# A change to a kernel

A Trainium2 kernel in raw Bass. Each change is traced through the code before it is run; then its result is given, and at the end why.

## The inputs

From the reference program:

~~~python
D_MODEL = 1024
BATCH = 1
SEQ = 256
DEPTH = 1
CTX_LEN = 256
GRID_W = 64
D_CONV = 1024
CONV_W = 3
N_Q_HEADS = 8
N_KV_HEADS = 2
HEAD_DIM = 128
GROUP = N_Q_HEADS // N_KV_HEADS
ROPE_THETA = 10000.0
D_FF = 2816
Q_BLOCK = 128
EPS = 1e-6
N_MOD = 9
Q_W = N_Q_HEADS * HEAD_DIM
KV_W = N_KV_HEADS * HEAD_DIM
PIECE_WIDTHS = (D_CONV, D_CONV, D_CONV, Q_W, KV_W, KV_W, 2 * D_MODEL)
D_IN = int(sum(PIECE_WIDTHS))
SPLITS = tuple(int(s) for s in np.cumsum(PIECE_WIDTHS)[:-1])
DEPTH_2 = 2
CHUNK = 64
A_HEADS = 4
A_WIDTH = D_MODEL
A_HEAD_DIM = A_WIDTH // A_HEADS
CONV_WIDTH = 4
B_HEADS = 8
B_WIDTH = D_MODEL
B_HEAD_DIM = B_WIDTH // B_HEADS
SB_BLOCK = 128
POOL_WINDOWS = (2, 4, 8, 16)
C_GROUPS = len(POOL_WINDOWS)
C_WIDTH = 2 * D_MODEL
C_GROUP_DIM = C_WIDTH // C_GROUPS
N_EVEN = (DEPTH_2 + 1) // 2
N_ODD = DEPTH_2 // 2
EVEN_SPLITS = [A_WIDTH] * 5 + [A_HEADS] * 2 + [B_WIDTH] * 4
EVEN_IN = sum(EVEN_SPLITS)
EVEN_OUT = A_WIDTH + B_WIDTH
ODD_IN = 2 * C_WIDTH
def setup_inputs(seed=0):
    out = dict(first_inputs(seed))
    for name, value in second_inputs(seed + 1).items():
        if name != "x":
            out[name + "_2"] = value
    return out
def setup_inputs(seed=0):
    import zlib
    import numpy as np
    out = dict(_drawn_inputs(seed))
    spreads = {}
    factors = {'q_norm_g': 8.0,
     'k_norm_g': 8.0,
     'post_norm_g_2': 2.909,
     'bias_i_2': 64.0,
     'head_norm_g_2': 4.2}
    for name, (base, spread) in spreads.items():
        noise = np.random.default_rng([zlib.crc32(name.encode()), seed]).standard_normal(out[name].shape)
        drawn = base * np.exp(spread * noise) if base else spread * noise
        out[name] = __import__('jax').numpy.asarray(drawn.astype(out[name].dtype))
    for name, factor in factors.items():
        out[name] = (out[name] * factor).astype(out[name].dtype)
    return out
~~~

## The kernel

This version passes the check below. Parts that the changes do not touch are left out, as marked.

~~~python
from contextlib import ExitStack
from dataclasses import dataclass, field
import numpy as np
import concourse.bass as bass
from concourse import mybir
F32 = mybir.dt.float32
F32R = mybir.dt.float32r
ALU = mybir.AluOpType
ACT = mybir.ActivationFunctionType
AX = mybir.AxisListType.X
D = 1024
T = 256
DFF = 2816
EPS = 1e-6
NEG = -1e30
WR = 6
SR = 4
LOOK = 3
NS = 6
LANES = 3
VEC = {}
# ... lines 22 to 25 left out
    VEC[_name] = (_at, _at + _n)
    _at += _n
NVEC = _at
CON = {}
_at = 0
for _name, _n in (("id", 128), ("one", 128), ("eps", 1), ("ee", 1), ("hot", 16), ("gat", 2), ("cnt", 26), ("perm", 128),
# ... lines 32 to 34 left out
    if _name == "cnt":
        EARLY = _at
NCON = _at
def constants():
# ... lines 39 to 58 left out
    row = (t // 64).astype(np.float32)[None, :] * inv[:, None]
# ... lines 60 to 75 left out
class Gemm:
    kind: str
    i: int
    g: int
    w: object
    r0: int
    nk: int
    c0: int
    cols: tuple
    turned: bool
    first: bool
    tiles: list = field(default_factory=list)
@dataclass
class Step:
# ... lines 90 to 94 left out
    k0: int = 0
    nk: int = 0
    chunk: int = 0
    load: int = 0
# ... lines 99 to 104 stand in the diff
        self.w = w
        self.seq, self.loads, self.chunks = [], [], []
        self.tile_end, self.tile_free, self.chunk_end = [], [], []
        self.count, self.marks, self.nsplit = {}, 0, 0
        self.bank_free, self.uses = {}, 0
        self.back, self.turn = [], 0
        self.mods = []
        self.stat, self.nb_free, self.roots = {}, None, {}
# ... lines 113 to 118 left out
    def up(self, name, n=1):
        self.count[name] = self.count.get(name, 0) + n
        return name, self.count[name]
    def at(self, name):
        return self.count.get(name, 0)
    def step(self, kind, **kw):
        s = Step(kind, **kw)
        self.seq.append(s)
        return s
    def bank(self, freed):
        b = 4 + self.uses % 3
        self.uses += 1
        before = self.bank_free.get(b)
        self.bank_free[b] = freed
        return b, before
    def load(self, src, nk, freed):
        self.loads.append((src, nk, freed))
        return len(self.loads) - 1
# ... lines 137 to 149 left out
    def call(self, fn, *args):
        self.prog.append(lambda: fn(*args))
    def split_to(self, n):
        while self.nsplit < len(self.chunks) and self.chunks[self.nsplit][0] <= n:
            self.step("split", chunk=self.nsplit)
            self.nsplit += 1
# ... lines 156 to 159 left out
    def gemm(self, kind, i, wt, r0, nk, c0, cols, turned=True, g=0, first=False, norm=False):
        n_tiles = 2 if turned else (cols[1] - cols[0]) // 128
        gm = Gemm(kind, i, g, wt, r0, nk, c0, cols, turned, first)
        k, parts = 0, []
        while k < nk:
            m = min(4, nk - k)
            src = wt[r0 + k * 128:r0 + (k + m) * 128, c0:c0 + 256].rearrange("(t p) c -> p t c", p=128)
            parts.append((k, m, self.chunk(src, m)))
            k += m
        def run():
            base = len(self.tile_end)
# ... lines 171 to 174 left out
            for k0, m, j in parts:
# ... lines 176 to 179 left out
                last = k0 + m == nk
# ... lines 181 to 198 left out
        for _ in range(2 if nk > 8 else 1):
            if self.mods:
                self.mod_part(*self.mods.pop(0))
    def chunk(self, src, m):
        j = len(self.chunks)
        n = self.load(src, m, [("wh", j + 1), ("wl", j + 1)])
        self.chunks.append((n, m))
        self.chunk_end.append(0)
        return j
    def mod_list(self, gs):
        for g in gs:
# ... lines 210 to 216 stand in the diff
        n = self.mod_load(g, k)
        def run():
            self.split_to(n + LOOK)
# ... lines 220 to 294 stand in the diff
            m = min(4, nk - k)
            src = wt[r0 + k * 128:r0 + (k + m) * 128, c0:c0 + 256].rearrange("(t p) c -> p t c", p=128)
            parts.append((k, m, self.chunk(src, m)))
            k += m
        def run():
            self.step("scales", a=1, b=4)
            n = self.chunks[parts[-1][2]][0]
            for v, cols in ((0, (256, 512)), (1, (0, 256))):
                gm = Gemm("fx1", 6, 12, wt, r0, nk, c0, cols, True, False)
                base = len(self.tile_end)
                gm.tiles = [base, base + 1]
                for _ in gm.tiles:
                    self.tile_end.append(0)
                    self.tile_free.append(self.up("xu1"))
                for i, (k0, m, j) in enumerate(parts):
                    last = k0 + m == nk
                    if v == 0:
                        self.split_to(n + 1)
# ... lines 313 to 319 stand in the diff
                            self.tile_end[t] = self.marks
# ... lines 321 to 326 stand in the diff
            self.split_to(n + 3)
        self.prog.append(run)
    def context_norm(self, i):
        if i == 1:
# ... lines 331 to 333 left out
        self.nb_free = self.up("sr")
        self.roots[name] = self.nb_free[1]
        return self.nb_free[1]
    def stats(self, name, pooled=True):
        self.stat[name] = (self.at("sq"), self.at("pa"), self.at("on"), self.nb_free)
        self.up("sq", 10 if name == "s2" else 8)
        if pooled:
            self.up("pa", 5)
# ... lines 342 to 373 stand in the diff
        for i in range(4):
            self.gemm("q", i, WIN, 0, 8, 3072 + 256 * i, LAT, first=i == 0)
            if i == 0:
                self.call(self.root, "n2", 1)
                self.call(lambda: self.step("os", a=1))
# ... lines 379 to 410 left out
        WAB = w["w_in_ab_2"]
        parts = []
        for c in range(2):
            src = WAB[c * 512:c * 512 + 512, 5120:5248].rearrange("(t p) c -> p t c", p=128)
# ... lines 415 to 457 left out
    def norm(self, n, scale=0, row=0):
# ... lines 459 to 587 left out
        for _ in range(5):
# ... lines 589 to 593 left out
    def stick(self, g):
# ... lines 595 to 597 left out
        for _ in range(3):
# ... lines 599 to 602 left out
        for _ in range(3):
            yield
        b, f = self.bank(self.up("k3"))
        b2, f2 = self.bank(self.up("k3"))
        self.step("k2", a=g, bank=b, free=f, bank2=b2, free2=f2)
        self.ready.update((("z", 2 * g), ("z", 2 * g + 1)))
        yield
def build_program(nc, w, out):
# ... lines 611 to 617 stand in the diff
                 "ezt eze sqe ske sve szt sze m1 m1p m1t m2 m2p m3 m3p m4 m4p md1 md2 mhh m5 m5s m5p m5r m6 zh zl "
                 "k1 k1p k1a k1l k1m k2 k2p k2e k3 k3p p0e p1e pst pm ope opc ph pl oze ome rh rl dv pvz")
        S = {n: ctx.enter_context(nc.semaphore(f"s_{n}")) for n in names.split()}
        SW = [ctx.enter_context(nc.semaphore(f"s_w{i}")) for i in range(WR)]
        SI = [ctx.enter_context(nc.semaphore(f"s_in{i}")) for i in range(7)]
        def sbuf(st, name, shape, dt=F32):
            return st.enter_context(nc.sbuf_tensor(name, shape, dt))
        V = sbuf(ctx, "V", [128, NVEC])
        C = sbuf(ctx, "C", [128, NCON])
        X = sbuf(ctx, "X", [128, 8, 512])
        W = sbuf(ctx, "W", [128, WR, 4, 256])
# ... lines 629 to 631 left out
        XH = sbuf(ctx, "XH", [128, 8, 512], F32R)
        XL = sbuf(ctx, "XL", [128, 8, 512], F32R)
        sbuf(ctx, "PAD1", [128, 16])
        TS = sbuf(ctx, "TS", [128, NS, 512])
        SQ = sbuf(ctx, "SQ", [128, 3, 512])
        RS = sbuf(ctx, "RS", [128, 2, 512])
        MOD = sbuf(ctx, "MOD", [128, 72, 2])
        AM = sbuf(ctx, "AM", [128, 3, 2, 8])
        GM = sbuf(ctx, "GM", [128, 2, 2, 8])
        SC = sbuf(ctx, "SC", [128, 16])
        RT = AM[:, 2, 1, 0:4]
        AC0 = sbuf(ctx, "AC0", [128, 4, 256])
        P = ctx.enter_context(nc.psum_tensor("P", [128, 8, 512], F32))
        NB = P[:, 7, :]
# ... lines 646 to 652 stand in the diff
            AC1 = sbuf(st, "AC1", [128, 4, 256])
            JK = sbuf(st, "JK", [128, 4, 256])
        with ExitStack() as st:
# ... lines 656 to 661 left out
            VV = sbuf(st, "VV", [128, 4, T])
            MC = sbuf(st, "MC", [128, 8, T])
            U = sbuf(st, "U", [128, 2, T + 2])
            PT = sbuf(st, "PT", [128, 2, 4, T])
# ... lines 666 to 669 left out
        with ExitStack() as st:
            sbuf(st, "PAD6", [128, 80])
            ZH, ZL = sbuf(st, "ZH", [128, 16, T], F32R), sbuf(st, "ZL", [128, 16, T], F32R)
            G = sbuf(st, "G", [4, 6, 384])
            AT = sbuf(st, "AT", [128, 2, 4])
            CV = sbuf(st, "CV", [128, 3, T + 3])
            E = {n: sbuf(st, f"E{n}", [128, 2, 2, T]) for n in "qkvoz"}
            EW = sbuf(st, "EW", [128, 2, 384])
# ... lines 678 to 684 left out
        ES = AC0[:, :, :].rearrange("p a b -> p (a b)")
        def vec(name, i=0, n=1):
            return V[:, VEC[name][0] + i:VEC[name][0] + i + n]
        def con(name, a=0, b=None, rows=128):
            s, e = CON[name]
            return C[0:rows, s + a:(e if b is None else s + b)]
        def mod(i, k, v):
            return MOD[:, 8 * i + k, v:v + 1]
        def parts(j):
            n, m = plan.chunks[j]
            cols = plan.loads[n][0].shape[2]
# ... lines 696 to 704 left out
        def rows_of(s):
            return MC[0:4, 7, :] if s == 2 else RS[0:4, 1, T * s:T * s + T]
        def head(s, i):
            if s < 2:
# ... lines 709 to 732 stand in the diff
                sp.dma_start(out[k * 128:k * 128 + 128, :], X[:, k, 256:512]).then_inc(S["out"], 16)
            sp.wait_ge(S["out"], 16 * 8)
        @block.tensor
        def _(pe):
            def ones(name, i):
                sq0, pa0, on0, nb = stat[name]
                n = WIDE[name]
                if name == "s6":
                    slot, parts_ = i % 3, 8
                    pe.wait_ge(S["sq"], sq0 + i + 1)
                else:
                    slot, parts_ = (0, 2, 1)[i], 3
                    if i == 0:
                        pe.wait_ge(S["pa"], pa0 + 5)
# ... lines 747 to 750 left out
                pe.matmul(NB[:, 0:n], con("one"), SQ[:, slot, 0:n], start=i == 0, stop=i == parts_ - 1) \
                    .then_inc(S["on"], 1)
            def chunk(s):
# ... lines 754 to 758 left out
                    xh, xl = MOVING.get(kind, (XH, XL))
                _, h, l = parts(s.chunk)
                pe.wait_ge(S["wl"], s.chunk + 1)
# ... lines 762 to 767 stand in the diff
                    if kk == 0 and t >= 4:
# ... lines 769 to 775 stand in the diff
                        elif kind in ("fx1", "fx2"):
                            pe.wait_ge(S["hl" + kind[2]], gm.g + kk + 1)
                        elif kind == "om":
# ... lines 779 to 782 left out
                    if gm.turned:
# ... lines 784 to 787 left out
                        mm = pe.matmul(o, l[:, k, c], xh[:, kk, a:b], start=False, stop=kk == gm.nk - 1)
                    else:
# ... lines 790 to 793 left out
                        mm = pe.matmul(o, xl[:, kk, c], h[:, k, :], start=False, stop=kk == gm.nk - 1)
                    if kk == gm.nk - 1 or (k == s.nk - 1 and j == len(gm.tiles) - 1):
                        mm.then_inc(S["g"], 1)
                    if kk == gm.nk - 1 and kind in SUMS and (kind[:2] != "fx" or gm.g == 12):
                        m = gm.i + j if kind[:2] == "fx" else 2 * gm.i + j
                        if m >= 6:
                            ones(SUMS[kind], m - 6)
# ... lines 801 to 808 stand in the diff
                    pe.wait_ge(S[s.free[0]], s.free[1])
                if s.kind == "ck":
# ... lines 811 to 828 stand in the diff
                        n = s.load + r
                        pe.wait_ge(SW[n % WR], 16 * (n // WR + 1))
                        for k in range(4):
                            mm = pe.matmul(ps[32 * k:32 * k + 32, 0:256], SCP[:, 4 * r + k, :], W[:, n % WR, k, :],
# ... lines 833 to 843 stand in the diff
                    c = slice(256 - 256 * s.a, 512 - 256 * s.a)
                    for i, slot in enumerate((0, 2, 1)):
                        if i:
                            pe.wait_ge(S["sq"], sq0 + 6 + 2 * s.a + i)
                        else:
                            pe.wait_ge(S["pa"], pa0 + 5)
                            pe.wait_ge(S[nb[0]], nb[1])
                        pe.matmul(NB[:, c], con("one"), SQ[:, slot, c], start=i == 0, stop=i == 2).then_inc(S["on"], 1)
# ... lines 852 to 896 left out
                elif s.kind == "turn":
                    pe.wait_ge(S["ap"], s.a + 1)
                    for c in range(4):
                        mm = pe.transpose(ps[:, c * 128:c * 128 + 128], TS[:, s.a % 3, c * 128:c * 128 + 128], con("id"))
# ... lines 901 to 999 left out
        def _(pool):
            for name in ("s2", "s3", "s4", "s5", "s7"):
                sq0, pa0, _, _ = stat[name]
# ... lines 1003 to 1010 left out
        def _(act):
            own = 0
            def square(name, k, *srcs):
                sq0, pa0, on0, _ = stat[name]
# ... lines 1015 to 1017 left out
                else:
                    slot = 0 if k == 0 else 1 + (k - 1) % 2
                    if k >= 3:
                        act.wait_ge(S["pa"], pa0 + k - 2)
                    elif on0:
                        act.wait_ge(S["on"], on0)
# ... lines 1024 to 1027 left out
                c = 0
                for src, scale in srcs:
                    n = src.shape[1]
                    sq = act.activation(SQ[:, slot, c:c + n], src, ACT.Square, scale=scale)
# ... lines 1032 to 1038 stand in the diff
                h = XH[:, k, a:b]
                act.wait_ge(S["nt"], NORMED[n] + q + 1)
                if shift is None:
                    act.activation(h, TS[:, q % NS, 0:T], ACT.Copy).then_inc(S["nh"], 1)
                else:
                    act.activation(h, TS[:, q % NS, 0:T], ACT.Identity, bias=shift).then_inc(S["nh"], 1)
            def evict(s):
# ... lines 1046 to 1050 left out
                for j, t in enumerate(gm.tiles):
# ... lines 1052 to 1169 left out
                    elif kind == "op":
# ... lines 1171 to 1174 left out
                        act.activation(PV[:, 3 * (c % 2), 16:16 + T], ps, ACT.Copy).then_inc(S["ope"], 1)
                    elif kind == "oz":
                        if g:
                            act.wait_ge(S["ome"], 4 * (g - 1) + k + 1)
                        act.activation(OZ[:, k, :], ps, ACT.Silu).then_inc(S["oze"], 1)
                    elif kind == "om":
                        c = 4 * g + k
# ... lines 1182 to 1192 stand in the diff
                    n, _ = plan.chunks[s.chunk]
                    a, h, _ = parts(s.chunk)
                    act.wait_ge(SW[n % WR], 16 * (n // WR + 1))
                    if s.chunk >= SR:
                        act.wait_ge(S["g"], plan.chunk_end[s.chunk - SR])
                    act.activation(h, a, ACT.Copy).then_inc(S["wh"], 1)
# ... lines 1199 to 1237 stand in the diff
                            high(1, k, 2 * k + v, cols, mod(0, k, v))
                elif s.kind == "os":
                    a = 256 - 256 * s.a
                    act.wait_ge(S["on"], stat["s2"][2] + 3 + 3 * s.a)
                    act.activation(RS[:, 0, a:a + T], NB[:, a:a + T], ACT.Sqrt, scale=1.0 / D, bias=con("eps")) \
                        .then_inc(S["sr"], 1)
# ... lines 1244 to 1247 left out
                elif s.kind == "norm":
                    name = HALF[s.a]
                    act.wait_ge(S["on"], stat[name][2] + (8 if name == "s6" else 3))
# ... lines 1251 to 1259 left out
                    last = {3: "ga", 4: ("hx", 2), 5: "even"}[s.a]
# ... lines 1261 to 1391 left out
        def _(dve):
            own = 0
            def base(n, k, q, cols, scale, r):
                if q >= NS:
                    dve.wait_ge(S["nl"], NORMED[n] + q - NS + 1)
                dve.scalar_tensor_tensor(TS[:, q % NS, 0:T], X[:, k, cols[0]:cols[1]], scale, r, ALU.mult, ALU.mult) \
                    .then_inc(S["nt"], 1)
# ... lines 1399 to 1406 left out
            def evict(s):
# ... lines 1408 to 1411 left out
                for j, t in enumerate(gm.tiles):
# ... lines 1413 to 1420 left out
                    elif kind[:2] == "fx":
# ... lines 1422 to 1425 left out
                        for v, (ca, cb) in ((0, (256, 512)), (1, (0, 256))):
# ... lines 1427 to 1429 left out
                            up = dve.scalar_tensor_tensor(X[:, k, ca:cb], ps[:, ca - a:cb - a], GM[:, m - 1, v, k:k + 1],
# ... lines 1431 to 1446 left out
                    elif kind == "bg":
                        y = TS[:, 4 + i % 2, T * j:T * j + T]
                        dve.wait_ge(S["yc"], k + 1)
                        dve.tensor_tensor(y, y, ps, ALU.mult).then_inc(S["bge"], 1)
                    elif kind == "mc":
                        dve.wait_ge(S["gte"], k + 1)
                        dve.scalar_tensor_tensor(MC[:, k, :], TS[:, 4 + i % 2, T * j:T * j + T], 1.0, ps, ALU.add,
                                                 ALU.mult).then_inc(S["mce"], 1)
                    elif kind == "ma":
                        x = X[:, k, 0:T]
                        dve.wait_ge(S["gae"], k + 1)
                        dve.scalar_tensor_tensor(x, x, 1.0, ps, ALU.add, ALU.mult).then_inc(S["mae"], 1)
# ... lines 1459 to 1465 stand in the diff
                        c, ch = 4 * i + 2 * (kind == "ek") + j, (8 if kind == "ek" else 0) + k
                        u, y = CV[:, c % 3, :], TS[:, c % 4, 0:T]
                        dve.wait_ge(S["cve"], c + 1)
                        for m in range(3):
                            if m:
                                dve.wait_ge(S["dv"], own)
                            st = dve.scalar_tensor_tensor(y, u[:, m:m + T], vec("cqk", 16 * m + ch), y, ALU.mult, ALU.add)
                            if m < 2:
                                st.then_inc(S["dv"], 1)
# ... lines 1475 to 1528 left out
            def doubling(cur, nxt, op, shifts):
                nonlocal own
                for st in shifts:
                    dve.wait_ge(S["dv"], own)
                    dve.tensor_tensor(G[:, nxt, 128:384], G[:, cur, 128:384], G[:, cur, 128 - st:384 - st], op) \
                        .then_inc(S["dv"], 1)
# ... lines 1535 to 1540 stand in the diff
                if s.kind == "split":
                    a, h, l = parts(s.chunk)
                    dve.wait_ge(S["wh"], s.chunk + 1)
                    dve.tensor_tensor(l, a, h.bitcast(F32), ALU.subtract).then_inc(S["wl"], 1)
                elif s.kind == "ck":
                    if s.k0 == 0 and s.gemm.first and s.gemm.kind == "q":
                        dve.memset(U[:, :, :], 0.0).then_inc(S["uz"], 1)
                    elif s.k0 == 0 and s.gemm.first and s.gemm.kind == "op" and s.gemm.g == 0:
                        dve.wait_ge(S["g"], end["p0"])
                        dve.memset(PV[:, :, :], 0.0).then_inc(S["pvz"], 1)
# ... lines 1551 to 1579 stand in the diff
                    low(1, *todo)
# ... lines 1581 to 1588 stand in the diff
                        col = mod(g, k, v)
                        td = dve.tensor_tensor_reduce(a if v == s.c - 1 else JK[:, :, :], a, (AC0, AC1)[v][:, :, :], 1.0, vec("bmod", 8 * g + k), ALU.mult,
# ... lines 1591 to 1604 stand in the diff
                elif s.kind == "oi":
                    r = RS[:, 0, 256 - 256 * s.a:512 - 256 * s.a]
                    dve.wait_ge(S["sr"], s.b)
                    dve.reciprocal(r, r).then_inc(S["dv"], 1)
                    own += 1
                    inverse = own
                elif s.kind == "nr":
                    v, cols = s.a, ((256, 512), (0, 256))[s.a]
                    dve.wait_ge(S["am"], 2)
                    dve.wait_ge(S["dv"], inverse)
# ... lines 1615 to 1622 left out
                elif s.kind == "norm":
                    if s.a == 4:
                        r2 = RS[:, 0, 256:512]
                        dve.wait_ge(S["tw"], 1)
                        dve.tensor_copy(r2, NB[:, T:2 * T]).then_inc(S["dv"], 1)
# ... lines 1628 to 1638 left out
                    last = {3: "ga", 4: ("hx", 2), 5: "even"}[s.a]
# ... lines 1640 to 1645 left out
                    for k in range(8):
                        scale = vec("pre1", k) if s.a == 5 else AM[:, 2, 1, k:k + 1] if s.a == 4 else AM[:, 2, 0, k:k + 1]
# ... lines 1648 to 1728 left out
                        dve.scalar_tensor_tensor(lf, lf, 0.0, t2, ALU.min, ALU.subtract).then_inc(S["dv"], 1)
# ... lines 1730 to 1736 left out
                        dve.tensor_copy(G[:, 4, 128:384], t2).then_inc(S["dv"], 1)
# ... lines 1738 to 1743 left out
                        dve.tensor_scalar(g4, g4, 0.0, -1.0, ALU.max, ALU.mult).then_inc(S["dv"], 1)
# ... lines 1745 to 1812 left out
                        dve.tensor_copy(zz, p).then_inc(S["dv"], 1)
# ... lines 1814 to 1877 left out
def kernel(**inputs):
# ... lines 1879 to 1881 left out
    arrays = {}
    for name in WEIGHTS:
        a = np.asarray(inputs[name])
# ... lines 1885 to 1892 stand in the diff
    arrays["xt"] = np.ascontiguousarray(np.asarray(inputs["x"])[0].T)
    arrays["ctxt"] = np.ascontiguousarray(np.asarray(inputs["ctx"])[0].T)
    aps = {n: nc.dram_tensor(f"in_{n}", a.shape, mybir.dt.from_np(a.dtype), kind="ExternalInput").ap()
           for n, a in arrays.items()}
    out = nc.dram_tensor("out_x", (D, T), F32, kind="ExternalOutput").ap()
# ... lines 1898 to 1900 left out
~~~

## The check

Each version is built for the chip and then run in the instruction-level simulator with its race detector on. The run must end, and the outputs must be finite and agree with the reference within bounds. A version can fail by a data race, a semaphore race, a deadlock, NaN or inf, wrong values, a read of memory that it has not written, or a refusal by the build. The simulator fills memory that was never written with NaN and refuses most reads of bytes that still belong to an earlier tile. The race detector takes semaphore waits and drains, with what follows from them, as order. Queue order serves between TensorE's matmuls and transposes, except in the row-tile case below; on another engine it does not order a compute instruction's write after an earlier compute instruction's read, whatever the distance. It also counts as data races, when nothing orders them, two engines on one PSUM bank and 32-partition quadrant, reads included; two matmuls from different row tiles of one tiling mode into one bank and quadrant; and two Pool instructions in which different Q7 cores both read or both write the same 16 partitions, the cores being counted from each operand's start partition. A wait on an engine's compute instruction covers its earlier compute instructions. Most reads of SBUF or PSUM bytes last written under another tensor's name are refused, padding included.

## Change 1, to the kernel above

~~~diff
--- before.py
+++ after.py
@@ -99,6 +99,7 @@
     bank: int = 0
     free: object = None
     bank2: int = 0
+    half: int = -1
     free2: object = None
 class Plan:
     def __init__(self, w):
@@ -210,7 +211,7 @@
             for k in range(8):
                 self.mods.append((g, k, 2 if g < 5 else 1))
     def mod_load(self, g, k):
-        i = (g - 1) * 8 + k
+        i = (g - 2) * 8 + k
         src = self.w["w_modt"][i * 128:i * 128 + 128, :].rearrange("p (t c) -> p t c", t=4)
         return self.load(src, 4, [("md", i + 1)])
     def mod_part(self, g, k, nv):
@@ -220,75 +221,72 @@
             self.step("mp", a=g, b=k, c=nv, load=n)
             self.split_to(n + LOOK + 1)
         self.prog.append(run)
-    def pass_over(self, kind, i, wt, nk, c0, cols):
-        gm = Gemm(kind, i, 0, wt, 0, nk, c0, cols, True, kind == "fa1")
-        return gm
-    def part(self, gm, k0, j):
-        if k0 == 0:
+    def half(self, gm, k0, j, h):
+        if k0 == 0 and h == 0:
             base = len(self.tile_end)
             gm.tiles = [base, base + 1]
             for _ in gm.tiles:
                 self.tile_end.append(0)
                 self.tile_free.append(self.up(self.EVICT[gm.kind]))
-        last = k0 + 4 == gm.nk
-        for t in gm.tiles if last else (0,):
-            self.marks += 1
-            if last:
-                self.tile_end[t] = self.marks
-        self.chunk_end[j] = self.marks
-        self.step("ck", gemm=gm, k0=k0, nk=4, chunk=j, a=int(last))
-    def start(self, scale, shift, fa, fb, chunks):
-        banks = []
-        ga, gb = fa, fb
-        def scales(k):
-            self.step("mp", a=1, b=k, c=2, load=scale[k])
-        def shifts(c):
-            b, f = self.bank(("mv", c + 1))
-            self.step("mm", a=c, load=shift[c], bank=b, free=f)
-            return b
+        last = h == 1 and k0 + 4 == gm.nk
+        if h == 1:
+            for t in gm.tiles if last else (0,):
+                self.marks += 1
+                if last:
+                    self.tile_end[t] = self.marks
+            self.chunk_end[j] = self.marks
+        self.step("ck", gemm=gm, k0=k0, nk=4, chunk=j, a=int(last), half=h)
+    def start(self, rows, fa, fb, chunks):
+        banks, n_rows = {}, 0
+        def row(g, c):
+            nonlocal n_rows
+            n_rows += 1
+            b, f = self.bank(("mr", n_rows) if g else ("mv", c + 1))
+            banks[c] = b
+            self.step("mm", a=n_rows - 1, load=rows[g, c], bank=b, free=f)
+        def turn(c):
+            self.step("mt", a=c, bank=banks[c])
         def split(i):
             self.split_to(self.chunks[chunks[i]][0])
+        self.step("s1", a=0)
         self.step("cb")
-        for k in range(2):
-            scales(k)
-        self.step("s1", a=0)
-        for k in range(2, 4):
-            scales(k)
+        row(1, 0)
         self.step("s1", a=1)
-        self.step("r1", a=0)
-        self.step("r2", a=0)
-        self.step("r1", a=1)
+        row(0, 0)
+        self.step("r1")
+        split(0)
+        turn(0)
+        self.step("fn", a=0)
+        row(1, 1)
+        self.half(fa, 0, chunks[0], 0)
+        split(1)
+        row(0, 1)
+        turn(1)
+        self.half(fb, 0, chunks[1], 0)
+        self.step("fn", a=1)
+        row(1, 2)
+        self.half(fa, 0, chunks[0], 1)
+        row(0, 2)
+        turn(2)
+        self.half(fb, 0, chunks[1], 1)
+        self.step("fn", a=2)
+        split(2)
+        row(1, 3)
+        row(0, 3)
+        turn(3)
+        self.half(fa, 4, chunks[2], 0)
+        split(3)
+        self.half(fb, 4, chunks[3], 0)
+        self.step("fn", a=3)
+        self.step("cs")
+        self.half(fa, 4, chunks[2], 1)
+        n = self.chunks[chunks[3]][0]
+        self.split_to(n + 1)
+        self.half(fb, 4, chunks[3], 1)
+        self.split_to(n + LOOK)
         self.up("sq", 8)
         self.up("on", 2)
-        self.nb_free = self.up("sr")
-        b = shifts(0)
-        self.step("r2", a=1)
-        split(0)
-        self.step("mt", a=0, bank=b)
-        self.step("fn", a=0)
-        split(1)
-        b = shifts(1)
-        self.step("mt", a=1, bank=b)
-        self.step("fn", a=1)
-        scales(4)
-        scales(5)
-        self.part(ga, 0, chunks[0])
-        b = shifts(2)
-        self.step("mt", a=2, bank=b)
-        self.step("fn", a=2)
-        self.part(gb, 0, chunks[1])
-        split(2)
-        scales(6)
-        scales(7)
-        b = shifts(3)
-        self.step("mt", a=3, bank=b)
-        self.step("fn", a=3)
-        split(3)
-        self.part(ga, 4, chunks[2])
-        n = self.chunks[chunks[3]][0]
-        self.split_to(n + 1)
-        self.part(gb, 4, chunks[3])
-        self.split_to(n + LOOK)
+        self.nb_free = ("nt", 16)
     def halves(self, wt, r0, nk, c0):
         parts, k = [], 0
         while k < nk:
@@ -313,7 +311,6 @@
                     elif i == 2:
                         self.step("oi", a=0, b=self.roots["n2", 0])
                         self.step("nr", a=0, b=0)
-                        self.split_to(n + 2)
                     for t in gm.tiles if last else (0,):
                         self.marks += 1
                         if last:
@@ -321,6 +318,7 @@
                     self.chunk_end[j] = self.marks
                     self.step("ck", gemm=gm, k0=k0, nk=m, chunk=j, a=int(last))
                     if v == 1 and i == 0:
+                        self.split_to(n + 2)
                         self.root("n2", 0)
                         self.step("os", a=0)
             self.step("nr", a=0, b=4)
@@ -342,32 +340,25 @@
         self.up("on", 6 if name == "s2" else 3 if pooled else 8)
     def build(self):
         w, LAT, ALL = self.w, (256, 512), (0, 512)
-        scale, shift, chunks = {}, {}, []
-        fa = self.pass_over("fa1", 0, w["ffn1_w_in"], 8, 0, ALL)
-        fb = self.pass_over("fb1", 0, w["ffn1_w_in"], 8, DFF, ALL)
-        def shift_load(c):
+        rows, chunks = {}, []
+        fa = Gemm("fa1", 0, 0, w["ffn1_w_in"], 0, 8, 0, ALL, True, True)
+        fb = Gemm("fb1", 0, 0, w["ffn1_w_in"], 0, 8, DFF, ALL, True, True)
+        def row_loads(g, c):
             for r in range(2):
-                src = w["w_mod0"][2 * c + r].rearrange("p (t c) -> p t c", t=4)
-                n = self.load(src, 4, [("mm", 2 * c + r + 1)])
-                shift.setdefault(c, n)
+                src = w["w_mod0"][8 * g + 2 * c + r].rearrange("p (t c) -> p t c", t=4)
+                n = self.load(src, 4, [("mm", 4 * c + 2 * (1 - g) + r + 1)])
+                rows.setdefault((g, c), n)
         def weights(gm, k0):
             src = gm.w[k0 * 128:k0 * 128 + 512, gm.c0:gm.c0 + 256].rearrange("(t p) c -> p t c", p=128)
             chunks.append(self.chunk(src, 4))
-        for k in range(4):
-            scale[k] = self.mod_load(1, k)
-        shift_load(0)
-        weights(fa, 0)
-        shift_load(1)
-        weights(fb, 0)
-        for k in range(4, 6):
-            scale[k] = self.mod_load(1, k)
-        shift_load(2)
-        for k in range(6, 8):
-            scale[k] = self.mod_load(1, k)
-        shift_load(3)
+        for c in range(4):
+            row_loads(1, c)
+            row_loads(0, c)
+            if c < 2:
+                weights((fa, fb)[c], 0)
         weights(fa, 4)
         weights(fb, 4)
-        self.call(self.start, scale, shift, fa, fb, chunks)
+        self.call(self.start, rows, fa, fb, chunks)
         self.mod_list([2, 3, 4, 5])
         self.ffn(1, w["ffn1_w_in"], w["ffn1_w_out"], ALL)
         WIN = w["w_in"]
@@ -611,7 +602,7 @@
     with ExitStack() as ctx:
         plan = Plan(w)
         seq, stat, end = plan.seq, plan.stat, plan.end
-        names = ("g wh wl scz sc mm mr mt mv md cb sq pa on sr ra ri rb am gm out sil1 hm1 hh1 hl1 xu1 sil2 hm2 hh2 hl2 xu2 "
+        names = ("g wh wl scz sc mm mr mt mv md cb tz sf sq pa on sr ra ri rb am gm out sil1 hm1 hh1 hl1 xu1 sil2 hm2 hh2 hl2 xu2 "
                  "nt nh nl "
                  "qe ke ve cge vce bge yh yl gte mce gae mae ma2 o2h o2l rse uz yc qs qh qr qi qb qn rm ro rd "
                  "as am1 am2 ae an ap atp at agp oh ol two tw fr fin gr0 gmm gfree gab gq att gz cve cvs cvt cvq eve eoe "
@@ -646,7 +637,8 @@
         GH, GL = {}, {}
         with ExitStack() as st:
             SCP = sbuf(st, "SCP", [128, 8, 32])
-            ROW = sbuf(st, "ROW", [128, 2, 256])
+            ROW = sbuf(st, "ROW", [128, 4, 256])
+            SQ1 = sbuf(st, "SQ1", [128, 2, 4, 512])
         with ExitStack() as st:
             sbuf(st, "PAD2", [128, 112])
             GH[1], GL[1] = sbuf(st, "GH1", [128, 12, 512], F32R), sbuf(st, "GL1", [128, 12, 512], F32R)
@@ -709,24 +701,21 @@
                 return Q[:, 4 * s + i, :], vec("qg"), True, ("qe", 4 * s + i + 1)
             c = T * (i % 2)
             return K[:, i // 2, c:c + T], vec("kg"), c > 0, ("ke", i // 2 + 1)
-        def squares(v, i):
-            return TS[:, i, :] if v == 0 else SQ[:, i, :] if i < 3 else TS[:, 4, :]
+        DG = TS[:, 5, :]
         block = ctx.enter_context(nc.Block())
         @block.sync
         def _(sp):
-            for v, acc in enumerate((AC0, AC1)):
-                sp.dma_start(acc[:, :, :], w["cc"][v:v + 1, :].partition_broadcast(128)
-                             .rearrange("p o (t c) -> p (o t) c", t=4)).then_inc(SI[4 + 2 * v], 16)
+            sp.dma_start(X[:, :, 256:512], w["xt"].rearrange("(k p) t -> p k t", p=128)).then_inc(SI[2], 16)
+            sp.dma_start(X[:, :, 0:256], w["ctxt"].rearrange("(k p) t -> p k t", p=128)).then_inc(SI[3], 16)
             for i, (src, m, _) in enumerate(plan.loads):
                 if i >= WR:
                     for name, v in plan.loads[i - WR][2]:
                         sp.wait_ge(S[name], v)
                 sp.dma_start(W[:, i % WR, 0:m, 0:src.shape[2]], src).then_inc(SW[i % WR], 16)
-                if i == 1:
-                    sp.dma_start(X[:, :, 256:512], w["xt"].rearrange("(k p) t -> p k t", p=128)).then_inc(SI[2], 16)
-                if i == 2:
-                    sp.dma_start(X[:, :, 0:256], w["ctxt"].rearrange("(k p) t -> p k t", p=128)).then_inc(SI[3], 16)
                 if i == 19:
+                    for v, acc in enumerate((AC0, AC1)):
+                        sp.dma_start(acc[:, :, :], w["cc"][v:v + 1, :].partition_broadcast(128)
+                                     .rearrange("p o (t c) -> p (o t) c", t=4)).then_inc(SI[4 + 2 * v], 16)
                     sp.dma_start(C[:, EARLY:NCON], w["consts"][:, EARLY:NCON]).then_inc(SI[5], 16)
             for k in range(8):
                 sp.wait_ge(S["pst"], 8 + k + 1)
@@ -762,6 +751,8 @@
                 order = [(j, k) for j in range(len(gm.tiles)) for k in range(s.nk)]
                 if gm.first:
                     order.sort(key=lambda o: o[1])
+                if s.half >= 0:
+                    order = order[len(order) // 2 * s.half:len(order) // 2 * (s.half + 1)]
                 for j, k in order:
                     t, kk = gm.tiles[j], s.k0 + k
                     ps = P[:, t % 4, :]
@@ -769,7 +760,7 @@
                         name, v = plan.tile_free[t - 4]
                         pe.wait_ge(S[name], v)
                     if gm.first and j == 0:
-                        if kind == "fa1":
+                        if kind in ("fa1", "fb1"):
                             pe.wait_ge(S["nl"], 2 * kk + 2)
                         elif kind == "k":
                             pe.wait_ge(S["nl"], NORMED[2] + 8 + kk + 1)
@@ -801,8 +792,9 @@
             def warm(n, bank=3):
                 for _ in range(n):
                     pe.matmul(P[:, bank, 0:256], con("one"), C[:, 0:256], start=True, stop=True)
-            pe.wait_ge(SI[1], 16)
-            warm(9)
+            pe.wait_ge(S["tz"], 1)
+            for _ in range(9):
+                pe.matmul(P[:, 3, 0:256], DG[:, 0:128], DG[:, 0:256], start=True, stop=True)
             for s in seq:
                 ps = P[:, s.bank, :]
                 if s.free is not None and s.kind not in ("g0", "g1"):
@@ -811,18 +803,14 @@
                     chunk(s)
                 elif s.kind == "s1":
                     pe.wait_ge(SI[1], 16)
-                    for i in range(4):
-                        pe.wait_ge(S["sq"], 4 * s.a + i + 1)
-                        for k in range(2):
-                            for t in range(2):
-                                c = 256 * k + 128 * t
-                                mm = pe.matmul(P[:, s.a, t:t + 1], squares(s.a, i)[:, c:c + 128], con("one", 0, 1),
-                                               start=i + k + t == 0, stop=i == 3 and k == 1 and t == 1)
+                    pe.wait_ge(S["sf"], 4 * s.a + 4)
+                    for t in range(2):
+                        c = 128 * t
+                        mm = pe.matmul(P[:, s.a, t:t + 1], SQ1[:, s.a, 0, c:c + 128], con("one", 0, 1), start=True, stop=True)
                     mm.then_inc(S["on"], 1)
-                elif s.kind == "r2":
-                    pe.wait_ge(S["ra"], 3 * s.a + 2)
-                    pe.matmul(NB[:, 0:256] if s.a == 0 else P[:, 2, 0:256], con("one"),
-                              TS[:, 5, 256 * s.a:256 * s.a + 256], start=True, stop=True).then_inc(S["rb"], 1)
+                elif s.kind == "r1":
+                    pe.wait_ge(S["ri"], 2)
+                    pe.matmul(NB, con("one"), DG, start=True, stop=True).then_inc(S["rb"], 1)
                 elif s.kind == "mm":
                     pe.wait_ge(S["sc"], 1)
                     for r in range(2):
@@ -833,11 +821,11 @@
                                            start=r == 0, stop=r == 1)
                         mm.then_inc(S["mm"], 1)
                 elif s.kind == "mt":
-                    pe.wait_ge(S["mr"], s.a + 1)
-                    for j in range(2):
-                        c = 256 * (s.a % 2) + 128 * j
-                        mm = pe.matmul(ps[:, 256 + 2 * j:258 + 2 * j], ROW[:, s.a % 2, 128 * j:128 * j + 128], con("gat"),
-                                       start=True, stop=True)
+                    pe.wait_ge(S["mr"], 2 * s.a + 2)
+                    for g in (1, 0):
+                        for j in range(2):
+                            mm = pe.matmul(ps[:, 256 + 4 * g + 2 * j:258 + 4 * g + 2 * j],
+                                           ROW[:, (2 * s.a + 1 - g) % 4, 128 * j:128 * j + 128], con("gat"), start=True, stop=True)
                     mm.then_inc(S["mt"], 1)
                 elif s.kind == "os":
                     sq0, pa0, on0, nb = stat["s2"]
@@ -1032,7 +1020,6 @@
                     c += n
                 sq.then_inc(S["sq"], 1)
             def root_table(i):
-                act.wait_ge(S["sc"], 1)
                 act.activation(SC[:, i:i + 1], con("eps"), ACT.Sqrt)
             def high(n, k, q, cols, shift):
                 a, b = cols
@@ -1182,11 +1169,8 @@
                         act.wait_ge(S["ome"], c + 1)
                         act.activation(RH[:, c, :], TS[:, 4 + c // 2 % 2, T * (c % 2):T * (c % 2) + T], ACT.Copy) \
                             .then_inc(S["rh"], 1)
+            act.dma_start(C[:, 0:EARLY], w["consts"][:, 0:EARLY]).then_inc(SI[1], 16)
             act.dma_start(V[:, :], w["vecs"]).then_inc(SI[0], 16)
-            act.dma_start(C[:, 0:EARLY], w["consts"][:, 0:EARLY]).then_inc(SI[1], 16)
-            act.wait_ge(SI[0], 16)
-            act.wait_ge(S["scz"], 1)
-            act.activation(SCP[:, :, 0:2], vec("c", 0, 16).rearrange("p (k v) -> p k v", v=2), ACT.Silu).then_inc(S["sc"], 1)
             for s in seq:
                 ps = P[:, s.bank, :]
                 if s.kind == "split":
@@ -1199,39 +1183,31 @@
                 elif s.kind == "ck" and s.a:
                     evict(s)
                 elif s.kind == "cb":
+                    act.wait_ge(SI[0], 16)
+                    act.wait_ge(S["scz"], 1)
+                    act.activation(SCP[:, :, 0:2], vec("c", 0, 16).rearrange("p (k v) -> p k v", v=2), ACT.Silu) \
+                        .then_inc(S["sc"], 1)
+                elif s.kind == "cs":
                     for v, acc in enumerate((AC0, AC1)):
                         act.wait_ge(SI[4 + 2 * v], 16)
                         act.activation(acc[:, :, :], acc[:, :, :], ACT.Silu).then_inc(S["cb"], 1)
                 elif s.kind == "mm":
                     act.wait_ge(S["mm"], 2 * s.a + 2)
-                    if s.a >= 2:
-                        act.wait_ge(S["mt"], s.a - 1)
-                    act.activation(ROW[:, s.a % 2, :], ps[:, 0:256], ACT.Copy).then_inc(S["mr"], 1)
+                    if s.a >= 4:
+                        act.wait_ge(S["mt"], s.a // 2 - 1)
+                    act.activation(ROW[:, s.a % 4, :], ps[:, 0:256], ACT.Copy).then_inc(S["mr"], 1)
                 elif s.kind == "s1":
-                    if s.a == 0:
-                        act.wait_ge(SI[1], 16)
-                        act.activation(RS[:, 1, 0:1], con("eps"), ACT.Sqrt)
                     act.wait_ge(SI[2 + s.a], 16)
                     for i in range(4):
-                        act.activation(squares(s.a, i).rearrange("p (k t) -> p k t", k=2),
+                        act.activation(SQ1[:, s.a, i, :].rearrange("p (k t) -> p k t", k=2),
                                        X[:, 2 * i:2 * i + 2, 256 - 256 * s.a:512 - 256 * s.a], ACT.Square) \
                             .then_inc(S["sq"], 1)
                 elif s.kind == "r1":
-                    v = s.a
-                    act.wait_ge(S["on"], v + 1)
-                    act.activation(RT[:, 2 * v:2 * v + 2], P[:, v, 0:2], ACT.Sqrt, scale=1.0 / D, bias=con("eps")) \
-                        .then_inc(S["ra"], 1)
-                    act.wait_ge(S["ri"], v + 1)
-                    for t in range(2):
-                        dg = act.activation(TS[:, 5, 256 * v + 128 * t:256 * v + 128 * t + 128], con("id"), ACT.Copy,
-                                            scale=RT[:, 2 * v + t:2 * v + t + 1])
-                    dg.then_inc(S["ra"], 1)
-                elif s.kind == "r2":
-                    v = s.a
-                    act.wait_ge(S["rb"], v + 1)
-                    cp = act.activation(RS[:, 0, 256 - 256 * v:512 - 256 * v], NB[:, 0:256] if v == 0 else P[:, 2, 0:256],
-                                        ACT.Copy)
-                    cp.then_inc(S["sr" if v else "ra"], 1)
+                    act.wait_ge(SI[1], 16)
+                    act.wait_ge(S["on"], 2)
+                    for v in range(2):
+                        sr = act.activation(RT[:, 2 - 2 * v:4 - 2 * v], P[:, v, 0:2], ACT.Sqrt, scale=1.0 / D, bias=con("eps"))
+                    sr.then_inc(S["ra"], 1)
                 elif s.kind == "fn":
                     for k in (2 * s.a, 2 * s.a + 1):
                         for v, cols in ((0, (256, 512)), (1, (0, 256))):
@@ -1459,7 +1435,7 @@
                         dve.wait_ge(S["mae"], k + 1)
                         dve.tensor_tensor(x, x, MC[:, k, :], ALU.add).then_inc(S["ma2"], 1)
                     elif kind == "res":
-                        dve.wait_ge(S["md"], 40)
+                        dve.wait_ge(S["md"], 32)
                         dve.scalar_tensor_tensor(X[:, k, 256:512], ps, mod(5, k, 0), X[:, k, 256:512], ALU.mult,
                                                  ALU.add).then_inc(S["rse"], 1)
                     elif kind in ("eq", "ek"):
@@ -1535,6 +1511,7 @@
                     own += 1
                     cur, nxt = nxt, cur
             SHIFTS = ((1, 2), (4, 8, 16), (32, 64, 128))
+            dve.memset(DG, 0.0).then_inc(S["tz"], 1)
             dve.memset(SCP[:, :, :], 0.0).then_inc(S["scz"], 1)
             for s in seq:
                 ps = P[:, s.bank, :]
@@ -1551,29 +1528,47 @@
                         dve.wait_ge(S["pvz"], 1)
                     if s.a:
                         evict(s)
+                elif s.kind == "s1":
+                    q = SQ1[:, s.a, :, :]
+                    for i in range(1, 4):
+                        dve.wait_ge(S["sq"], 4 * s.a + i + 1)
+                        if i > 1:
+                            dve.wait_ge(S["sf"], 4 * s.a + i - 1)
+                        dve.tensor_tensor(q[:, 0, :], q[:, 0, :], q[:, i, :], ALU.add).then_inc(S["sf"], 1)
+                    dve.wait_ge(S["sf"], 4 * s.a + 3)
+                    dve.tensor_tensor(q[:, 0, 0:256], q[:, 0, 0:256], q[:, 0, 256:512], ALU.add).then_inc(S["sf"], 1)
+                elif s.kind == "r1":
+                    dve.wait_ge(S["ra"], 1)
+                    dve.reciprocal(RT, RT).then_inc(S["ri"], 1)
+                    dve.wait_ge(S["ri"], 1)
+                    dve.wait_ge(SI[1], 16)
+                    for t in range(4):
+                        dg = dve.tensor_scalar(DG[:, 128 * t:128 * t + 128], con("id"), RT[:, t:t + 1], None, ALU.mult)
+                    dg.then_inc(S["ri"], 1)
                 elif s.kind == "mt":
                     c = s.a
                     dve.wait_ge(S["mt"], c + 1)
                     dve.wait_ge(SI[0], 16)
-                    dve.wait_ge(S["md"], 2 * c + 2)
                     for v in range(2):
-                        dve.tensor_tensor(MOD[:, 2 * c:2 * c + 2, v], ps[:, 256 + v:256 + v + 3:2], vec("bmod", 2 * c, 2),
-                                          ALU.add)
+                        for g in (1, 0):
+                            b0 = VEC["bmod"][0] + 8 * g + 2 * c
+                            td = dve.tensor_tensor(MOD[:, 8 * g + 2 * c:8 * g + 2 * c + 2, v],
+                                                   ps[:, 256 + 4 * g + v:256 + 4 * g + v + 3:2], V[:, b0:b0 + 2], ALU.add)
+                    td.then_inc(S["dv"], 1)
+                    own += 1
+                    dve.wait_ge(S["dv"], own)
+                    for v in range(2):
                         td = dve.scalar_tensor_tensor(AM[:, 0, v, 2 * c:2 * c + 2], MOD[:, 8 + 2 * c:10 + 2 * c, v],
                                                       1.0, vec("n1", 2 * c, 2), ALU.add, ALU.mult)
                     td.then_inc(S["mv"], 1)
-                elif s.kind == "r1":
-                    v = s.a
-                    dve.wait_ge(S["ra"], 3 * v + 1)
-                    dve.reciprocal(RT[:, 2 * v:2 * v + 2], RT[:, 2 * v:2 * v + 2]).then_inc(S["ri"], 1)
                 elif s.kind == "fn":
                     todo = None
                     dve.wait_ge(S["mv"], s.a + 1)
+                    dve.wait_ge(S["rb"], 1)
                     for k in (2 * s.a, 2 * s.a + 1):
                         for v, cols in ((0, (256, 512)), (1, (0, 256))):
                             q = 2 * k + v
-                            dve.wait_ge(S["sr" if v else "ra"], 1 if v else 3)
-                            base(1, k, q, cols, AM[:, 0, v, k:k + 1], RS[:, 0, cols[0]:cols[1]])
+                            base(1, k, q, cols, AM[:, 0, v, k:k + 1], NB[:, cols[0]:cols[1]])
                             if todo:
                                 low(1, *todo)
                             todo = (k, q, cols, mod(0, k, v))
@@ -1581,8 +1576,8 @@
                 elif s.kind == "mp":
                     n, g, k = s.load, s.a, s.b
                     dve.wait_ge(SW[n % WR], 16 * (n // WR + 1))
-                    if s.c == 2 and 8 * (g - 1) + k:
-                        dve.wait_ge(S["md"], 8 * (g - 1) + k)
+                    if s.c == 2 and 8 * (g - 2) + k:
+                        dve.wait_ge(S["md"], 8 * (g - 2) + k)
                     for v in range(s.c):
                         dve.wait_ge(S["cb"], v + 1)
                         a = W[:, n % WR, :, :]
@@ -1591,14 +1586,14 @@
                                                       ALU.add, col)
                     td.then_inc(S["md"], 1)
                 elif s.kind == "scales":
-                    dve.wait_ge(S["md"], 8 * s.b)
+                    dve.wait_ge(S["md"], 8 * (s.b - 1))
                     for v in range(2 if s.a < 2 else 1):
                         dve.scalar_tensor_tensor(AM[:, s.a, v, :], MOD[:, 8 * s.b:8 * s.b + 8, v], 1.0,
                                                  vec("n2" if s.a == 1 else "n3", 0, 8), ALU.add, ALU.mult) \
                             .then_inc(S["am"], 1)
                 elif s.kind == "gates":
                     i = 2 if s.a == 1 else 8
-                    dve.wait_ge(S["md"], 8 * i)
+                    dve.wait_ge(S["md"], 8 * (i - 1))
                     for v in range(3 - s.a):
                         td = dve.tensor_scalar(GM[:, s.a - 1, v, :], MOD[:, 8 * i:8 * i + 8, v], 0.5, None, ALU.mult)
                     td.then_inc(S["gm"], 1)
@@ -1885,8 +1880,8 @@
         arrays[name] = np.ascontiguousarray(a[0] if a.shape[0] == 1 else a)
     wm = arrays.pop("w_mod")
     arrays["w_mod0"] = np.ascontiguousarray(
-        wm[:, 0:1024].reshape(2, 4, 128, 4, 256).transpose(3, 0, 2, 1, 4)).reshape(8, 128, 1024)
-    arrays["w_modt"] = np.ascontiguousarray(wm[:, 1024:].T)
+        wm[:, 0:2048].reshape(2, 4, 128, 2, 4, 256).transpose(3, 4, 0, 2, 1, 5)).reshape(16, 128, 1024)
+    arrays["w_modt"] = np.ascontiguousarray(wm[:, 2048:].T)
     arrays["cc"] = np.stack([np.asarray(inputs["c"])[0], np.asarray(inputs["c_ctx"])])
     arrays["vecs"] = vectors(inputs)
     arrays["consts"] = constants()
~~~

### Trace

**Step 1. The hunks in order.**
- `Step` gains `half`.
- `mod_load` counts from g=2, so the `md` numbers drop by 8.
- `start` is rewritten: row products for g=1 and g=0, half chunks of fa/fb, and `nb_free = ("nt", 16)`.
- `halves` moves `split_to(n + 2)`.
- `build` reorders the loads.
- Semaphores `tz` and `sf` are new.
- ROW grows to 4 slots and SQ1 (16 KiB) is new, both in the short scope.
- DG aliases `TS[:, 5, :]`.
- SP issues X first, and AC0/AC1 after load 19.
- PE: half slices, `nl` waits for fb1, a zero warm-up, new s1/r1/mt.
- ACT: new cb/cs/mm/s1/r1; `root_table` loses its wait on `sc`.
- DVE: new s1/r1/mt; fn reads NB; `md` constants change.
- Host: `w_mod0` has 16 blocks, `w_modt` starts at column 2048.

**Step 2. Host layout.** Columns 0:2048 reshape to (r, k, p, g, c, 256). The transpose (3,4,0,2,1,5) gives (g, c, r, p, k, 256), so the block index is 8g+2c+r, the one `row_loads` uses. `w_modt` row block (g-2)*8+k starts at column 2048, so g=2, k=0 is block 0. Indices agree.

**Step 3. `md` values.** Group g is complete at 8(g-1). Scales b=4 waits 24, b=7 waits 48; gates i=2 waits 8, i=8 waits 56; `res` waits 32 for g=5. Beyond these, `mp`'s own wait at 8(g-2)+k and the release in `mod_load`, any further `md` wait would lie in lines left out.

**Step 4. Loads and ring.** Loads 0-3 are c=0, 4 is fa0, 5-8 c=1, 9 fb0, 10-13 c=2, 14-17 c=3, 18 fa4, 19 fb4. Release values `4*c + 2*(1-g) + r + 1` run 1..16 in PE's row order. Could a split wait on a load that needs later work? Load 9 needs load 3, `mm` 4, from row(0,0), which precedes `split(1)`. Load 10 needs `wh`/`wl` 1 from `split(0)`. Load 15 needs `wh`/`wl` 2 from `split(1)`. Load 18 needs `mm` 11 and load 19 `mm` 12, both from row(0,2), ahead of `split(2)`. AC0/AC1 follow load 19 and `cs` comes later. Load 20 needs load 14, `mm` 13 from row(1,3). No cycle.

**Step 5. Banks.** The eight rows take 4,5,6,4,5,6,4,5. Row(0,1) on bank 4 waits `mr` 1; row(1,2) on 5 waits `mv` 1; row(0,2) on 6 waits `mr` 3; row(1,3) on 4 waits `mv` 2; row(0,3) on 5 waits `mr` 5. `banks[c]` last holds the g=0 row's bank, and `mt` writes its columns 256:264 only after `mr` 2c+2, so ACT's read is over. DVE reads after `mt` c+1, and the bank is reused only after `mv`. Every access pair on one bank is separated by a wait.

**Step 6. ROW slots.** Rows a=0..7 use a%4. `mt` c reads (2c+1-g)%4: slots 0,1 for c=0, 2,3 for c=1. Rows 4,5 wait `mt` 1 and rows 6,7 wait `mt` 2, the readers of the old contents.

**Step 7. Statistics.** ACT squares into SQ1 slots 0..3. DVE adds slot 1 after `sq` 4a+2, slot 2 after `sq` 4a+3 and `sf` 4a+1, slot 3 after `sq` 4a+4 and `sf` 4a+2; the fold waits `sf` 4a+3 and makes 4a+4, PE's wait. The in-place chain is ordered by semaphore each time. PE's N=1 products go to banks 0 and 1, each `start=True`; the PSUM page of the Trainium skill says this clears bits and not data, so column 0 survives the product for column 1.

**Step 8. r1.** ACT waits `on` 2. v=0 (latent, columns 256:512) goes to RT[2:4], v=1 to RT[0:2]. DVE takes the reciprocal after `ra` 1, waits `ri` 1, then `SI[1]`, and builds four diagonals; the last raises `ri` to 2. PE sums DG over partitions into NB: columns 0:256 come from RT[0:2] and 256:512 from RT[2:4], matching fn's slices. `base` has X in SBUF and NB in PSUM, one PSUM tensor, which is legal.

**Step 9. DG as TS slot 5.** Does q=5 overwrite DG while PE reads it? fn waits `rb` 1 first. Does DVE overwrite the zeros during warm-up? `ra` follows `on` 2, which comes from PE after its warm-up. Both reads have ended.

**Step 10. Banks 0, 1 and 7 afterwards.** fa tile 0 starts after `nl` 2, which follows `rb`, `ri` and `ra`, so ACT's reads of banks 0/1 are complete. The next product on NB waits `nt` 16, the sixteenth `base`, the last reader of NB. `up("sr")` is gone from both plan and ACT, so `roots` stays consistent.

**Step 11. Halves of chunks.** `first` sorts by k, giving 8 pairs: h=0 takes k=0,1 and h=1 takes k=2,3. The increments are: fa0 one, fb0 one, fa4 two, fb4 two, all in h=1, and `marks` counts 1, 2, 3-4, 5-6 in the same order. `nl` needs: first halves of k0=0 need 4, after fn 0; second need 8, after fn 1; k0=4 first halves need 12, after fn 2; last need 16, after fn 3. fb now waits too. fa owns tiles 0,1 and fb 2,3.

**Step 12. mt on DVE.** Columns 256+4g+2j+v are read with step 2 and bias 8g+2c. MOD is written, then `dv` is raised and waited on before AM reads it. ACT's bias mod(0,k,v) is covered by `nt`. V is covered by `SI[0]`.

**Step 13. Overlap with GH1.** SCP 1024 + ROW 4096 + SQ1 16384 = 21504 bytes. The next scope has PAD2 at 448 bytes and GH1 up to 25024, so only these two lie over the new buffers; AC1 follows GH1 and GL1. Could GH1 be written while SQ1 or ROW is read? The eviction lines are left out, but the products they consume complete with a `g` mark after all s1 and mt instructions on PE, and PE's `sf` and `mr` waits cover DVE's adds and ACT's writes. SCP, ROW and SQ1 are not read after that in printed lines. The short scope's 21504 bytes stay below the size of the GH1 scope, so the peak size does not grow.

**Step 14. Removed waits.** ACT's early `SI[1]` wait now stands in r1, ahead of every `con("eps")`. cb has `SI[0]` and `scz`. `root_table` writes SC and reads C, neither produced under `sc`. DVE's X reads follow `sq` 8, which follows `SI[2]` and `SI[3]`.

**Step 15. Moved `split_to(n + 2)`.** The chunk four after the first part needs the final `chunk_end` of that part, set by the v=1, i=0 step. The split now comes directly after that step; PE reaches it with weights already split, so there is no cycle and the slot's reader is finished.

**Step 16. Weighing.** No fault follows from the printed lines. The riskiest new access is fn's write to TS slot 5 over DG, closed by `dve.wait_ge(S["rb"], 1)`, with SQ1 beneath GH1 next, closed through `g`. What remains is a hidden fixed count of `md` or `sr`. The forecast is a pass.

Verdict before the run: it passes the check (chance of passing: 86 in 100).

### Result

The version passed the check. It also gave the right result on a Trainium2 chip.

## Why change 1 passed

A near version failed with a data race:

~~~text
PsumBankConflict: PSUM bank conflict (core 0): Activation READ(P) and the earlier PE WRITE(P) both use PSUM bank 4, partitions 0-31, and nothing orders them: the earlier instruction is PE instruction #64 and engine Activation is only synchronized with PE instructions through #62.
Prior Instruction I-1370 :  PE Matmult out=[dt.float32@P_set+2310:[[4096, 128], [1, 2]]] in=[dt.float32@C_set+274:[[1966, 128], [1, 2]], dt.float32@ROW_set+640:[[1024, 128], [1, 128]]] start_tensor_calc=True stop_tensor_calc=True tile_size=(128, 128) tile_position=(0, 0) 
[cut]
~~~

From that version to this one:

~~~diff
--- before.py
+++ after.py
@@ -822,6 +822,6 @@
                         mm.then_inc(S["mm"], 1)
                 elif s.kind == "mt":
+                    pe.wait_ge(S["mr"], 2 * s.a + 2)
                     for g in (1, 0):
-                        pe.wait_ge(S["mr"], 2 * s.a + 2 - g)
                         for j in range(2):
                             mm = pe.matmul(ps[:, 256 + 4 * g + 2 * j:258 + 4 * g + 2 * j],
~~~

The new `mt` step could most easily break on its bank. `banks[c]` ends as the bank of the g=0 row, so both groups' products land at columns 256:264 of the bank whose columns 0:256 ACT copies into ROW. `pe.wait_ge(S["mr"], 2 * s.a + 2)` before the loop holds all four products until that copy has finished.

In the near version the wait was `2 * s.a + 2 - g` inside the loop, with g=1 first. That covers the ROW slot read by the g=1 products, but not ACT's read of the g=0 row's bank.

The message fits c=1. P offset 2310 is 4·512 + 262, and 262 = 256+4+2, so g=1, j=1. ROW offset 640 is slot 2, second half. Row(0,1) is the fourth row, on bank 4; its copy raises `mr` to 4, while the near version's g=1 products waited only for 3. The ACT access is very likely this copy, since the message does not print that instruction.

The deciding rule is in the check and the PSUM page: two engines on one bank and 32-partition quadrant need an order, even at different columns. The page reports such collisions as errors with wrong data on trn2. No chip run of the near version is shown.

The trace in hindsight. Step 5 decided it: `mt` writes 256:264 "only after `mr` 2c+2, so ACT's read is over", exactly the line the near version weakened. Its bank sequence 4,5,6,4,5,6,4,5 recounts correctly. Step 16 ranked the DG overwrite as riskiest; that access is also closed, by `dve.wait_ge(S["rb"], 1)`.

Step 13 rested on left-out eviction lines, step 14's claim about `con("eps")` on unprinted `root_table` calls, and step 3's b=7 case and remaining `md` waits on unprinted lines. The pass settles, for the simulated run, the doubt about a hidden stale `md` or `sr` count.

To carry over. When matmuls write spare columns of a PSUM bank that another engine is evacuating, check that the wait covers that engine's read of the bank, and not only the SBUF operand each matmul needs.
